# A change to a kernel

A Trainium2 kernel in raw Bass. Each change is traced through the code before it is run; then its result is given, and at the end why.

## The inputs

From the reference program:

~~~python
D_MODEL = 1024
BATCH = 1
SEQ = 1024
DEPTH = 1
DEC_BATCH = 8
DEC_SEQ = 1
PAST_LEN = 8192
PAGE_SIZE = 128
RWKV_HEAD_DIM = 64
RWKV_HEADS = D_MODEL // RWKV_HEAD_DIM
RWKV_WIDTH = RWKV_HEADS * RWKV_HEAD_DIM
LORA_DECAY = max(32, int(round(1.8 * D_MODEL ** 0.5 / 32)) * 32)
LORA_ICLR = max(32, int(round(1.8 * D_MODEL ** 0.5 / 32)) * 32)
LORA_VRES = max(32, int(round(1.3 * D_MODEL ** 0.5 / 32)) * 32)
RWKV_GN_EPS = 64e-5
GLA_HEADS = 4
GLA_KEY_WIDTH = D_MODEL // 2
GLA_VAL_WIDTH = D_MODEL
GLA_DK = GLA_KEY_WIDTH // GLA_HEADS
GLA_DV = GLA_VAL_WIDTH // GLA_HEADS
GLA_GATE_RANK = 16
GLA_GATE_NORMALIZER = 16.0
GLA_CHUNK = 64
GLA_NORM_EPS = 1e-5
FFN_HIDDEN = ((((8 * D_MODEL + 2) // 3) + 255) // 256) * 256
NORM_EPS = 1e-6
SHIFT_SIZES = (RWKV_WIDTH, RWKV_WIDTH, RWKV_WIDTH, LORA_DECAY, LORA_ICLR)
REST_SIZES = (GLA_KEY_WIDTH, GLA_KEY_WIDTH, GLA_VAL_WIDTH, GLA_GATE_RANK, D_MODEL, D_MODEL)
N_SHIFT = sum(SHIFT_SIZES)
def setup_inputs(seed: int = 0) -> dict:
    key = jax.random.key(seed)
    ks = iter(jax.random.split(key, 40))
    f32 = jnp.float32
    def nrm(shape, scale):
        return jax.random.normal(next(ks), shape, f32) * scale
    def unif(shape, lo, hi):
        return jax.random.uniform(next(ks), shape, f32, lo, hi)
    L, Lv, D = DEPTH, DEPTH - 1, D_MODEL
    return {
        'x_prompt': nrm((BATCH, SEQ, D), 1.0),
        'x_sample': nrm((DEC_BATCH, DEC_SEQ, D), 1.0),
        'state_shift': nrm((L, DEC_BATCH, D), 1.0),
        'state_wkv': nrm((L, DEC_BATCH, RWKV_HEADS, RWKV_HEAD_DIM, RWKV_HEAD_DIM), 0.05),
        'state_gla': nrm((L, DEC_BATCH, GLA_HEADS, GLA_DK, GLA_DV), 0.05),
        'norm_mix': 1.0 + nrm((L, D), 0.05),
        'w_in': nrm((L, D, N_IN), D ** -0.5),
        'mu_shift': unif((L, N_SHIFT), 0.0, 1.0),
        'rwkv_w0': unif((L, RWKV_WIDTH), -6.0, -1.0),
        'rwkv_w2': nrm((L, LORA_DECAY, RWKV_WIDTH), 0.5 * LORA_DECAY ** -0.5),
        'rwkv_a0': nrm((L, RWKV_WIDTH), 0.1),
        'rwkv_a2': nrm((L, LORA_ICLR, RWKV_WIDTH), 0.5 * LORA_ICLR ** -0.5),
        'rwkv_k_k': 0.85 + nrm((L, RWKV_WIDTH), 0.05),
        'rwkv_k_a': 1.0 + nrm((L, RWKV_WIDTH), 0.05),
        'rwkv_r_k': nrm((L, RWKV_HEADS, RWKV_HEAD_DIM), 0.1),
        'rwkv_lnx_g': 1.0 + nrm((L, RWKV_WIDTH), 0.05),
        'rwkv_lnx_b': nrm((L, RWKV_WIDTH), 0.01),
        'vres_w1': nrm((Lv, D, LORA_VRES), D ** -0.5),
        'vres_mu': unif((Lv, LORA_VRES), 0.0, 1.0),
        'vres_w2': nrm((Lv, LORA_VRES, RWKV_WIDTH), 0.5 * LORA_VRES ** -0.5),
        'vres_v0': nrm((Lv, RWKV_WIDTH), 0.1),
        'gla_a2': nrm((L, GLA_GATE_RANK, GLA_KEY_WIDTH), GLA_GATE_RANK ** -0.5),
        'gla_ab': nrm((L, GLA_KEY_WIDTH), 0.01),
        'gla_norm_g': 1.0 + nrm((L, GLA_DV), 0.05),
        'w_o': nrm((L, D, D), D ** -0.5),
        'norm_ffn': 1.0 + nrm((L, D), 0.05),
        'ffn_w_gu': nrm((L, D, 2 * FFN_HIDDEN), D ** -0.5),
        'ffn_w_down': nrm((L, FFN_HIDDEN, D), FFN_HIDDEN ** -0.5),
        'norm_final': 1.0 + nrm((D,), 0.05),
    }
def setup_inputs(seed=0):
    import zlib
    import numpy as np
    out = dict(_drawn_inputs(seed))
    spreads = {}
    factors = {'rwkv_lnx_b': 8.0, 'gla_ab': 8.0}
    for name, (base, spread) in spreads.items():
        noise = np.random.default_rng([zlib.crc32(name.encode()), seed]).standard_normal(out[name].shape)
        drawn = base * np.exp(spread * noise) if base else spread * noise
        out[name] = jnp.asarray(drawn.astype(out[name].dtype))
    for name, factor in factors.items():
        out[name] = (out[name] * factor).astype(out[name].dtype)
    return out
~~~

## The kernel

This version passes the check below. Parts that the changes do not touch are left out, as marked.

~~~python
from contextlib import ExitStack
# ... lines 2 to 7 stand in the diff
AX_X = mybir.AxisListType.X
P = 128
D = 1024
KT = D // P
T = 1024
NS = 8
TS = T + NS
XC = T + 2 * NS
HD = 64
NP = D // P
# ... lines 18 to 22 left out
VT = DV // P
CG = 128
NG = T // CG
F = 2816
FT = F // P
# ... lines 28 to 34 left out
TB = [(0, 344), (344, 344), (688, 344)]
PB = [(0, 342), (342, 342), (684, 340)]
LEVELS = [2, 4, 8, 16, 32]
C_ONES, C_BONES, C_ID, C_IDS, C_NIDS = 0, 128, 256, 384, 448
# ... lines 39 to 44 left out
C_DELTA = C_CAUSAL + 128
C_EPS = C_DELTA + NS
NCONST = C_EPS + 3
# ... lines 48 to 51 left out
W_LORA = 4096
WP = 4224
G_Q, G_K, G_V, G_B = 0, 1024, 2048, 4096
WG = 6144
# ... lines 56 to 61 stand in the diff
            return ctx.enter_context(nc.semaphore(name))
        def at(off, *dims):
            n = 1
            for d in dims:
                n *= d
            assert off + n <= 53200
            v = arena[:, off:off + n]
            if len(dims) == 1:
                return v
            names = "abcd"[:len(dims)]
            return v.rearrange("p (" + " ".join(names) + ") -> p " + " ".join(names),
                               **{names[j]: dims[j] for j in range(1, len(dims))})
        XN = at(0, KT, XC)
        MG = at(8320, KT, TS)
        WB = at(16576, WG)
        PAR = at(22720, NP, NPAR)
# ... lines 78 to 82 left out
        SMALL = 23960
        CON = at(24832, NCONST)
        ONES = CON[:, C_ONES:C_ONES + 128]
        BONES = CON[:, C_BONES:C_BONES + 128]
        IDF = CON[:, C_ID:C_ID + 128]
# ... lines 88 to 95 stand in the diff
        N_WLO = at(A0 + 3096, KT, 128)
        N_T0 = at(A0 + 4120, 1 + XC)
        N_WGLO = at(A0 + 5168, KT, 16)
        o = A0
# ... lines 100 to 129 left out
        o = A0
# ... lines 131 to 140 left out
        PPB = [at(aofs + 1024 * j, 8, 2 * CR) for j in range(2)]
        KE = at(take(T), T)
        ldofs = take(TS)
        LD = at(ldofs, TS)
# ... lines 145 to 150 stand in the diff
        GTB = [at(epofs, 8, 2 * CR), at(16576 + WP, 8, 2 * CR)]
        RK = at(take(TS), TS)
        TG = at(take(TS), TS)
        O = at(take(T), T)
# ... lines 155 to 169 left out
        assert max(gla_end, pair_end) <= 53200, (gla_end, pair_end)
        Q_R, Q_KP, Q_V, Q_KK, Q_KA, Q_W = range(6)
        SV = at(SMALL, 6, NP, NS)
        SB = at(SMALL + 384, NP, NS)
        STG = at(SMALL + 448, NP, NS)
# ... lines 175 to 200 stand in the diff
        x_loaded, con_loaded, par_loaded = sem("x_loaded"), sem("con_loaded"), sem("par_loaded")
        lo_w_loaded = sem("lo_w_loaded")
        done = [sem(f"bank{b}_done") for b in range(3)]
        out_of = [sem(f"bank{b}_evacuated") for b in range(3)]
        sq_ready, sq_used, rs_ready, xn_ready = sem("sq_ready"), sem("sq_used"), sem("rs_ready"), sem("xn_ready")
        v_step = sem("vector_step")
# ... lines 207 to 245 left out
        merged = sem("pair_merged")
        pairs_over = sem("pairs_over")
# ... lines 248 to 267 left out
        st_loaded = sem("sample_state_loaded")
        sv_done = sem("sample_values_transposed")
        sv_ready = sem("sample_values_ready")
        pool_step = sem("gpsimd_step")
        sa_step = sem("sample_vector_step")
        so_ready, so_done = sem("sample_out_ready"), sem("sample_out_transposed")
        osq_ready = sem("sample_root_ready")
# ... lines 275 to 292 stand in the diff
        J_GLA, PER_GLA = 3, 6
        J_PAIR, PER_PAIR = J_GLA + GH * PER_GLA, 10
        J_WO = J_PAIR + NP * PER_PAIR
        J_N2 = J_WO + KT + 1
        J_FFN = J_N2
        J_DOWN = J_FFN + 2 * FT
        J_N3 = J_DOWN + KT + 1
# ... lines 300 to 304 left out
        ends = {(job, b): slot(m) for m, (job, b, kt, n) in enumerate(PRODUCTS) if kt == n - 1}
# ... lines 306 to 311 left out
        def _(sp):
# ... lines 313 to 319 left out
            sp.dma_start(GAINS, gains[:, :, :]).then_inc(par_loaded, 16)
            sp.dma_start(MULO[:, 0:1], mu_lo[:, :]).then_inc(par_loaded, 16)
            sp.dma_start(GPAR, glapar[:, :]).then_inc(par_loaded, 16)
            with sp.Fori(0, GH) as h:
                sp.wait_ge(done[2], h * PER_GLA + (J_GLA - 1))
                sp.dma_start(WB, w_gla[h, :, :]).then_inc(gw_loaded, 16)
                sp.dma_start(GA2[0:16, :], w_gla2[h, :, :]).then_inc(gw_loaded, 16)
            sp.wait_ge(done[2], J_PAIR - 1)
            sp.dma_start(WB[:, 0:WP], w_pair[0, :, :]).then_inc(pw, 16)
# ... lines 329 to 364 stand in the diff
            sp.wait_ge(g_stored, 32 * GH)
            sp.wait_ge(s_stored, 16 * NP)
            sp.wait_ge(shift_stored, 16)
            sp.wait_ge(stored, 16 * (1 + KT))
        @block.gpsimd
        def _(pool):
            pool.wait_ge(xn_ready, KT)
            pool.dma_start(shT[:, :, :], XN[:, :, T - 1:TS]).then_inc(shift_stored, 16)
            with pool.Fori(0, GH) as h:
# ... lines 374 to 387 left out
            nc.gpsimd.tensor_tensor(S1, QQ[:, Q_V, :].unsqueeze(2).to_broadcast([P, HD, HD]),
                                    QQ[:, Q_KP, :].unsqueeze(1).to_broadcast([P, HD, HD]), ALU.mult).then_inc(pool_step, 1)
        @block.tensor
        def _(pe):
            def mm(out, lhsT, rhs, start, stop):
                return nc.tensor.matmul(out, lhsT, rhs, start=start, stop=stop)
            def gate(s, value):
                pe.wait_ge(s, value)
                pe.nop(nofuse=True)
# ... lines 397 to 417 left out
            with pe.Fori(0, GH) as h:
# ... lines 419 to 421 left out
                for b, (c0, n) in enumerate(XT):
                    gate(out_of[b], j0)
                    mm(bank[b][:, 0:n], GA2[0:16, :], GLO[0:16, c0:c0 + n], True, True).then_inc(done[b], 1)
# ... lines 425 to 459 left out
                for c in range(NG):
                    gate(g_sp, h * (NG + 1) + (c + 1))
                    mm(bank[4][:, 0:DV], KTM[:, c, :], VTM[:, c, :], True, True).then_inc(g_sps, 1)
# ... lines 463 to 470 left out
                mm(bank[3][0:NS, 0:P], GK_[:, T:TS], IDF, True, True).then_inc(g_kst, 1)
# ... lines 472 to 511 left out
            def chunk_step(i, c, stage):
# ... lines 513 to 519 left out
                if stage == 1:
# ... lines 521 to 523 left out
                    mm(bank[4][:, 0:HD], YB[c // 8][:, c % 8, :], RH, True, True).then_inc(u_done, 1)
# ... lines 525 to 537 left out
            def head_sums(src, blocks, before):
                for b, (c0, n) in enumerate(blocks):
                    gate(out_of[b], before)
                    mm(bank[b][:, 0:n], BONES, src[:, c0:c0 + n], True, True).then_inc(done[b], 1)
# ... lines 542 to 550 left out
            def chunk_products(i, previous):
# ... lines 552 to 589 left out
                for lv in range(len(LEVELS)):
# ... lines 591 to 608 left out
                    for hf in range(2):
# ... lines 610 to 619 left out
                        for c in range(8):
                            cc = 8 * hf + c
                            last = mm(bank[YBANK[hf]][:, c * CR:(c + 1) * CR], PPB[hf][:, c, :], Y[:, cc, :], True, True)
# ... lines 623 to 630 left out
            with pe.Fori(1, NP) as i:
                for s in range(SLOTS):
                    chunk_step(i - 1, s // 3, s % 3)
                    for m in range(len(PRODUCTS)):
                        if slot(m) == s:
                            projection(i, m)
# ... lines 637 to 662 stand in the diff
                    for b, (c0, n) in enumerate(TB):
                        if kt == 0:
                            pe.wait_ge(out_of[b], before)
                        last = mm(bank[b][:, 0:n], ONES, bufs[kt % 2][:, c0:c0 + n], kt == 0, kt == KT - 1)
                        if kt == KT - 1:
                            last.then_inc(done[b], 1)
# ... lines 669 to 693 stand in the diff
            def f(out, in_, func, bias=0.0, scale=1.0):
                return nc.scalar.activation(out, in_, func, bias=bias, scale=scale)
            for kt in range(KT):
                if kt == 0:
# ... lines 698 to 700 left out
                f(N_SQ[kt % 2], XN[:, kt, 0:TS], ACT.Square).then_inc(sq_ready, 1)
            act.wait_ge(con_loaded, 16)
            act.wait_ge(par_loaded, 16 * 5)
            for b, (c0, n) in enumerate(TB):
                act.wait_ge(done[b], J_NORM)
                f(N_RS[:, c0:c0 + n], bank[b][:, 0:n], ACT.Sqrt, EPS[0], 1.0 / D).then_inc(out_of[b], 1)
            for b, (c0, n) in enumerate(XB):
                act.wait_ge(done[b], J_LO)
                f(N_T0[:, 1 + c0:1 + c0 + n], bank[b][:, 0:n], ACT.Copy, scale=MULO[:, 0:1]).then_inc(mu_ready, 1)
            for b, (c0, n) in enumerate(XB):
                act.wait_ge(done[b], J_GLO)
                nc.scalar.copy(GLO[0:16, c0:c0 + n], bank[b][0:16, 0:n]).then_inc(out_of[b], 1)
            act.wait_ge(lo_ready, 1)
            f(LO[0:64, 0:TS], LO[0:64, 0:TS], ACT.Tanh).then_inc(a_step, 1)
            with act.Fori(0, GH) as h:
# ... lines 716 to 721 left out
                f(E0, E0, ACT.Exp, scale=-1.0).then_inc(a_step, 1)
                act.wait_ge(a_step, h + 2)
                f(E0, E0, ACT.Ln, bias=1.0).then_inc(g_ln, 1)
                for vt in range(VT):
                    for b, (c0, n) in enumerate(XT):
                        act.wait_ge(done[b], j0 + (2 + vt))
                        f(TGB[:, vt, c0:c0 + n], bank[b][:, 0:n], ACT.Tanh, scale=0.5).then_inc(out_of[b], 1)
                act.wait_ge(g_scan, h + 1)
                f(EPG, GB, ACT.Exp, scale=1.0 / GATE_NORM).then_inc(g_exp, 1)
                f(EMG, GB, ACT.Exp, scale=-1.0 / GATE_NORM).then_inc(g_exp, 1)
                f(GDM, GDE, ACT.Exp, scale=1.0 / GATE_NORM).then_inc(g_exp, 1)
                f(GAS, LA[:, T:TS], ACT.Exp, scale=1.0 / GATE_NORM).then_inc(g_exp, 1)
                for tt in range(9):
                    rows = P if tt < 8 else NS
                    act.wait_ge(g_vps, h * 9 + (tt + 1))
                    nc.scalar.copy(VTM[0:rows, tt, :], bank[3 + tt % 2][0:rows, 0:DV]).then_inc(g_v, 1)
                for q in range(2):
                    act.wait_ge(g_kt, h * 2 + (q + 1))
                    nc.scalar.copy(KTM[:, 4 * q:4 * q + 4, :].rearrange("p a b -> p (a b)"), bank[5][:, :]).then_inc(g_ktm, 1)
                for c in range(NG):
                    act.wait_ge(g_sp, h * (NG + 1) + (c + 1))
                    f(SF, SP[c % 2], ACT.Copy, scale=GF[:, c:c + 1]).then_inc(g_sf, 1)
# ... lines 744 to 747 left out
                nc.scalar.copy(GKS[0:NS, :], bank[3][0:NS, 0:P]).then_inc(g_ksm, 1)
                act.wait_ge(g_os, h + 1)
                nc.scalar.copy(OG[:, :, T:TS], bank[6][:, 0:VT * NS].rearrange("p (a b) -> p a b", b=NS)).then_inc(g_og, 1)
                act.wait_ge(g_og, h * (NG + 1) + NG + 1)
                f(GSQ, OG, ACT.Square).then_inc(g_sq, 1)
                for b, (c0, n) in enumerate(TB):
                    act.wait_ge(done[b], j0 + 6)
                    f(E0[:, c0:c0 + n], bank[b][:, 0:n], ACT.Sqrt, EPS[2], 1.0 / DV).then_inc(out_of[b], 1)
            def first_phase(i, s):
                j0 = base(i)
                def tanh(dst, job, b, bias):
                    c0, n = XT[b]
                    act.wait_ge(done[b], j0 + JOB[job])
                    f(dst[:, c0:c0 + n], bank[b][:, 0:n], ACT.Tanh, CUR[:, bias:bias + 1], 0.5).then_inc(out_of[b], 1)
                def mix(job, b, mu):
# ... lines 763 to 766 left out
                    f(T0[:, 1 + c0:1 + c0 + n], bank[b][:, 0:n], ACT.Copy, scale=CUR[:, mu:mu + 1]).then_inc(mu_ready, 1)
                def squares_of_k():
                    act.wait_ge(out_of[2], j0 + 3)
                    f(EM, K, ACT.Square, scale=CUR[:, P_KK:P_KK + 1]).then_inc(ksq, 1)
                def root(b):
                    c0, n = TB[b]
                    act.wait_ge(done[b], j0 + JOB["N"])
                    f(EM[:, c0:c0 + n], bank[b][:, 0:n], ACT.Sqrt).then_inc(out_of[b], 1)
                def decays():
                    act.wait_ge(ldr, i + 1)
                    f(EP[:, :, 1:65], B.rearrange("p (c t) -> p c t", t=CR), ACT.Exp).then_inc(ept, 1)
                    f(SV[:, Q_W, i, :], LD[:, T:TS], ACT.Exp).then_inc(ept, 1)
                def inverse_decays():
                    act.wait_ge(kk_ready, i + 1)
                    f(EM[:, 0:T], B, ACT.Exp, scale=-1.0).then_inc(ept, 1)
# ... lines 782 to 797 left out
            def chunk_side(i, s):
                c = s // 3
                if s % 3 == 0:
                    act.wait_ge(s_ready, i * (NC + 1) + (c + 1))
                    f(SD, SS[c % 2], ACT.Copy, scale=DC[:, c:c + 1]).then_inc(s_scaled, 1)
                if s % 3 == 2 and c % 8 == 7:
                    act.wait_ge(o_done, i * NC + (c + 1))
                    nc.scalar.copy(O[:, (c - 7) * CR:(c + 1) * CR], bank[6 + c // 8][:, :]).then_inc(o_ready, 1)
            def norm_square(i, job):
                act.wait_ge(out_of[2], job)
                f(EM[:, 0:T], O, ACT.Square).then_inc(var_sq, 1)
            def norm_root(i, job):
                for b, (c0, n) in enumerate(PB):
                    act.wait_ge(done[b], job)
                    f(EM[:, c0:c0 + n], bank[b][:, 0:n], ACT.Sqrt, EPS[1], 1.0 / HD).then_inc(out_of[b], 1)
            def second_phase(i, previous):
# ... lines 814 to 825 left out
                for lv in range(len(LEVELS) + 1):
                    for hf in range(2):
                        act.wait_ge(inv_yr, i * 11 + (1 if lv == 0 else 2 * lv + hf))
                        for e in range(2):
                            r = slice(64 * e, 64 * e + 64)
                            nc.scalar.copy(YB[hf][r, :, r], Y[r, 8 * hf:8 * hf + 8, :]).then_inc(inv_yb, 1)
                    for b, (c0, n) in enumerate(XT):
                        if lv != (3, 4, 4)[b]:
                            continue
                        if previous and b == 0:
                            act.wait_ge(merged, i)
                        act.wait_ge(done[b], job + 1)
                        f(TG[:, c0:c0 + n], bank[b][:, 0:n], ACT.Tanh, scale=0.5).then_inc(out_of[b], 1)
# ... lines 839 to 842 left out
            with act.Fori(1, NP) as i:
                act.wait_ge(p_start, i + 1)
                for s in range(SLOTS):
                    chunk_side(i - 1, s)
                    first_phase(i, s)
                first_phase(i, SLOTS)
# ... lines 849 to 885 stand in the diff
            steps = [0]
            def step(ins):
                ins.then_inc(v_step, 1)
                steps[0] += 1
                dve.wait_ge(v_step, steps[0])
            def loop_step(i, per):
# ... lines 892 to 896 left out
                def end(passes):
                    assert n[0] == per, n[0]
# ... lines 899 to 917 left out
            def shift(dst, t0, rest, ready, job):
                for b, (c0, n) in enumerate(XB):
                    dve.wait_ge(mu_ready, ready(b))
                    m = min(n, T - c0)
                    ins = V_.scalar_tensor_tensor(dst[:, c0:c0 + m], bank[b][:, 0:m], rest, t0[:, c0:c0 + m],
                                                  ALU.mult, ALU.add)
                    if b == 2:
                        ins = V_.scalar_tensor_tensor(dst[:, T:TS], bank[b][:, T - c0:TS - c0], rest,
# ... lines 926 to 934 left out
            with dve.Fori(0, GH) as h:
# ... lines 936 to 949 left out
                V_.tensor_tensor(B3, B3, each(GDE, CG), ALU.subtract).then_inc(g_scan, 1)
# ... lines 951 to 954 left out
                for b, (c0, n) in enumerate(XT):
                    dve.wait_ge(done[b], j0 + 4)
                    m = min(n, T - c0)
                    ins = V_.tensor_tensor(GK_[:, c0:c0 + m], bank[b][:, 0:m], EMG[:, c0:c0 + m], ALU.mult)
# ... lines 959 to 961 left out
                for b, (c0, n) in enumerate(XT):
                    dve.wait_ge(done[b], j0 + 5)
                    m = min(n, T - c0)
                    ins = V_.scalar_tensor_tensor(GQ_[:, c0:c0 + m], bank[b][:, 0:m], DK ** -0.5, EPG[:, c0:c0 + m],
# ... lines 966 to 1005 left out
            def first_phase(i, s, st):
# ... lines 1007 to 1018 left out
                def shift_block(dst, job, b, rest):
# ... lines 1020 to 1022 left out
                    ins = V_.scalar_tensor_tensor(dst[:, c0:c0 + m], bank[b][:, 0:m], par1(rest), T0[:, c0:c0 + m],
                                                  ALU.mult, ALU.add)
                    if b == 2:
                        ins = V_.scalar_tensor_tensor(dst[:, T:TS], bank[b][:, T - c0:TS - c0], par1(rest),
# ... lines 1027 to 1085 left out
            def merge(i, job, part, st):
# ... lines 1087 to 1094 left out
                if part == 4:
# ... lines 1096 to 1098 left out
                    V_.tensor_tensor(MG[:, i, 0:T], MG[:, i, 0:T], O, ALU.add).then_inc(merged, 1)
            def second_phase(i, previous, st):
# ... lines 1101 to 1128 left out
                V_.tensor_tensor(X_, over(IDS, NC), X_, ALU.subtract).then_inc(inv_xr, 1)
                V_.tensor_tensor(Y, over(IDS, NC), Y, ALU.subtract).then_inc(inv_yr, 1)
                for lv in range(len(LEVELS)):
# ... lines 1132 to 1142 left out
                    for hf in range(2):
                        cs = slice(8 * hf, 8 * hf + 8)
                        if lv < len(LEVELS) - 1:
                            dve.wait_ge(inv_xd, i * 8 + (2 * lv + hf + 1))
                            V_.tensor_tensor(X_[:, cs, :], X_[:, cs, :],
                                             bank[5 + hf][:, :].rearrange("p (c t) -> p c t", t=CR),
                                             ALU.subtract).then_inc(inv_xr, 1)
                        dve.wait_ge(inv_yd, i * 10 + (2 * lv + hf + 1))
                        V_.tensor_tensor(Y[:, cs, :], Y[:, cs, :],
                                         bank[YBANK[hf]][:, :].rearrange("p (c t) -> p c t", t=CR),
                                         ALU.subtract).then_inc(inv_yr, 1)
# ... lines 1154 to 1169 left out
            for s in range(SLOTS + 1):
                first_phase(0, s, step)
            second_phase(0, False, step)
            with dve.Fori(1, NP) as i:
# ... lines 1174 to 1180 left out
                end(NP - 1)
            for s in range(SLOTS):
                chunk_side(NP - 1, s)
            centre(NP - 1, J_WO - 1, step)
            for part in range(5):
                merge(NP - 1, J_WO, part, step)
# ... lines 1187 to 1192 stand in the diff
                return QQ[:, q, :]
            step(V_.tensor_tensor(S2, S0, over(vec(Q_KK), HD), ALU.mult))
            step(V_.tensor_reduce(SA, S2, AX_X, ALU.add))
            step(V_.tensor_tensor(S2, each(SA, HD), over(vec(Q_KA), HD), ALU.mult))
            step(V_.tensor_tensor(S0, S0, over(vec(Q_W), HD), ALU.mult))
            step(V_.tensor_tensor(S0, S0, S2, ALU.subtract))
            dve.wait_ge(pool_step, 1)
            V_.tensor_tensor(S0, S0, S1, ALU.add).then_inc(state_new, 1)
            dve.wait_ge(state_new, 1)
            step(V_.tensor_tensor(S2, S0, over(vec(Q_R), HD), ALU.mult))
            step(V_.tensor_reduce(OO, S2, AX_X, ALU.add))
            step(V_.tensor_reduce(ST[:, 0:1], OO, AX_X, ALU.add))
            step(V_.tensor_scalar(ST[:, 1:2], ST[:, 0:1], 1.0 / HD, None, ALU.mult))
            step(V_.tensor_scalar(OO, OO, ST[:, 1:2], None, ALU.subtract))
            step(V_.tensor_tensor(OSQ, OO, OO, ALU.mult))
            V_.tensor_reduce(ST[:, 3:4], OSQ, AX_X, ALU.add).then_inc(sa_step, 1)
            dve.wait_ge(osq_ready, 1)
            step(V_.reciprocal(ST[:, 5:6], ST[:, 4:5]))
            for e in range(2):
                V_.tensor_scalar(O2[0:64, e * HD:(e + 1) * HD], OO[64 * e:64 * e + 64, :],
                                 ST[64 * e:64 * e + 64, 5:6], None, ALU.mult).then_inc(so_ready, 1)
            dve.wait_ge(a_step, 2 + GH)
            step(V_.tensor_tensor(SO, SO, each(PAR[:, :, P_LNG], NS), ALU.mult))
            step(V_.tensor_tensor(SO, SO, each(PAR[:, :, P_LNB], NS), ALU.add))
# ... lines 1217 to 1248 stand in the diff
def constants():
    import numpy as np
    c = np.zeros((P, NCONST), np.float32)
    t = np.arange(P) % HD
    j = np.arange(CR)
    eye = np.eye(HD, dtype=np.float32)
    c[:, C_ONES:C_ONES + 128] = 1
    c[:, C_BONES:C_BONES + 128] = np.arange(P)[:, None] // HD == np.arange(P)[None] // HD
    c[:, C_ID:C_ID + 128] = np.eye(P)
# ... lines 1258 to 1262 left out
    head = (np.arange(P)[:, None] // HD == np.arange(P)[None] // HD)
# ... lines 1264 to 1269 left out
    for n, m in enumerate(LEVELS):
        off = (t[:, None] // (2 * m) == j[None] // (2 * m)) & (t[:, None] // m > j[None] // m)
# ... lines 1272 to 1315 left out
        "w_o": np.stack([tiles(a["w_o"][0], m * 128, 128) for m in range(KT)]),
        "w_gu": np.stack([np.concatenate([tiles(wgu, f * 128, 128), tiles(wgu, F + f * 128, 128)], 1)
                          for f in range(FT)]),
        "w_d": np.stack([tiles(wd, m * 128, 128) for m in range(KT)]),
# ... lines 1320 to 1337 left out
~~~

## The check

Each version is built for the chip and then run in the instruction-level simulator with its race detector on. The run must end, and the outputs must be finite and agree with the reference within bounds. A version can fail by a data race, a semaphore race, a deadlock, NaN or inf, wrong values, a read of memory that it has not written, or a refusal by the build. The simulator fills memory that was never written with NaN and refuses most reads of bytes that still belong to an earlier tile.

## Change 1, to the kernel above

~~~diff
--- before.py
+++ after.py
@@ -2,6 +2,7 @@
 import concourse.bass as bass
 from concourse import mybir
 F32 = mybir.dt.float32
+F32R = mybir.dt.float32r
 I32 = mybir.dt.int32
 ACT = mybir.ActivationFunctionType
 ALU = mybir.AluOpType
@@ -56,6 +57,22 @@
 def hybrid_step(nc, xT, prevT, gains, consts, w_lo, w_glo, mu_lo, w_gla, w_gla2, glapar, w_pair, par,
                 gla_s, wkv_s, w_o, w_gu, w_d, yT, shT, wkvp, glap, wkvs, glas):
     with ExitStack() as ctx:
+        def rounded(name, off, n):
+            with ExitStack() as below:
+                if off:
+                    below.enter_context(nc.sbuf_tensor(name + "_below", [P, off], F32))
+                return below.enter_context(nc.sbuf_tensor(name, [P, n], F32R))
+        A0 = 24832 + NCONST + 3 * KT
+        A0 += -A0 % 8
+        WOUT, WFFN = A0 + 8264, 24832 + C_BONES
+        MGHR = [rounded(f"merged_high{kt}", kt * TS, TS) for kt in range(KT)]
+        MGLR = [rounded(f"merged_low{kt}", 8320 + kt * TS, TS) for kt in range(KT)]
+        WOHR = [rounded(f"wo_high{j}", WOUT + 1024 * j, D) for j in range(2)]
+        WOLR = [rounded(f"wo_low{j}", WOUT + 2048 + 1024 * j, D) for j in range(2)]
+        XHR = MGHR
+        XLR = [rounded(f"x_low{kt}", 8256 + kt * TS, TS) for kt in range(KT)]
+        WGHR = [rounded(f"gate_up_high{q}", WFFN + 2048 * q, D) for q in range(2)]
+        WGLR = [rounded(f"gate_up_low{q}", WFFN + 2048 * q + 1024, D) for q in range(2)]
         arena = ctx.enter_context(nc.sbuf_tensor("arena", [P, 53200], F32))
         bank = [ctx.enter_context(nc.psum_tensor(f"bank{n}", [P, 512], F32)) for n in range(8)]
         def sem(name):
@@ -88,8 +105,6 @@
         IDS = CON[:, C_IDS:C_IDS + 64]
         NIDS = CON[:, C_NIDS:C_NIDS + 64]
         GAINS = at(24832 + NCONST, 3, KT)
-        A0 = 24832 + NCONST + 3 * KT
-        A0 += -A0 % 8
         EPS = [CON[:, C_EPS + j:C_EPS + j + 1] for j in range(3)]
         N_SQ = [at(A0 + 1032 * j, TS) for j in range(2)]
         N_RS = at(A0 + 2064, TS)
@@ -145,6 +160,7 @@
         B = at(ldofs, T)
         PP = at(ldofs, NC, CR)
         KP = at(take(TS), TS)
+        KP_END = o
         EM = at(take(TS), TS)
         epofs = take(NC * 65)
         EP = at(epofs, NC, 65)
@@ -175,26 +191,36 @@
         SO = at(SMALL + 512, NP, NS)
         SM_END = SMALL + 576
         assert SM_END <= 24832
-        s_ = A0
-        S0 = at(s_, HD, HD)
-        S1 = at(s_ + 4096, HD, HD)
-        S2 = at(s_ + 8192, HD, HD)
-        QQ = at(s_ + 12288, 6, HD)
-        SA = at(s_ + 12672, HD)
-        OO = at(s_ + 12736, HD)
-        ST = at(s_ + 12800, 8)
-        O2 = at(s_ + 12808, 2 * HD)
-        OSQ = at(s_ + 12936, HD)
-        XN2 = at(0, KT, TS)
+        S0 = at(16576, HD, HD)
+        S1 = at(A0 + 4096, HD, HD)
+        S2 = at(A0, HD, HD)
+        s_ = 16576 + 4096
+        QQ = at(s_, 6, HD)
+        SA = at(s_ + 384, HD)
+        OO = at(s_ + 448, HD)
+        ST = at(s_ + 512, 8)
+        O2 = at(s_ + 520, 2 * HD)
+        OSQ = at(s_ + 648, HD)
+        assert s_ + 712 <= 22720 and KP_END >= A0 + 8192
+        MGH = at(0, KT, TS)
+        assert KP_END == WOUT
+        f_ = WOUT
+        WOH = [at(f_ + 1024 * j, KT, 128) for j in range(2)]
+        WOL = [at(f_ + 2048 + 1024 * j, KT, 128) for j in range(2)]
+        F_SQ = [at(f_ + 4096 + 1032 * j, TS) for j in range(2)]
+        F_RS = at(f_ + 6160, TS)
+        XH = at(0, KT, TS)
+        XL = at(8256, KT, TS)
         H = at(16576, KT, TS)
-        f_ = A0
-        WO = [at(f_ + 1024 * j, KT, 128) for j in range(2)]
-        F_SQ = [at(f_ + 2048 + 1032 * j, TS) for j in range(2)]
-        F_RS = at(8320 + 6912, TS)
-        WGU = [at(8320 + 2048 * j, 2, KT, 128) for j in range(2)]
+        w_ = WFFN
+        WGH = [at(w_ + 2048 * j, KT, 128) for j in range(2)]
+        WGL = [at(w_ + 2048 * j + 1024, KT, 128) for j in range(2)]
+        assert C_BONES + 4096 <= C_EPS and C_ONES + 128 <= C_BONES
         f0 = A0
         ACTV = at(f0, FT, TS)
         assert f0 + FT * TS <= 53200, f0
+        KH = FT // 2
+        WD0 = [at(w_ + 2048 * j, KH, 128) for j in range(2)]
         WD = [at(8320 + 4096, FT, 128), at(8320, FT, 128)]
         Y_SQ = [at(1032 * j, TS) for j in range(2)]
         Y_RS = at(2064, TS)
@@ -275,18 +301,15 @@
         mg_ready = sem("merged_ready")
         h_loaded = sem("h_loaded")
         wo_loaded = [sem(f"wo_loaded{j}") for j in range(2)]
-        wo_used = sem("wo_used")
-        h_ready = sem("h_ready")
-        sq2, sq2_used, rs2 = sem("ffn_square_ready"), sem("ffn_square_used"), sem("ffn_root_ready")
-        xn2_ready = sem("ffn_input_ready")
+        mg_hi, mg_lo = sem("merged_high_ready"), sem("merged_low_ready")
+        wo_hi, wo_lo = sem("wo_high_ready"), sem("wo_low_ready")
+        sq2, sq2_used = sem("ffn_square_ready"), sem("ffn_square_used")
+        xn2_ready, x_hi, x_lo = sem("ffn_input_ready"), sem("ffn_input_high_ready"), sem("ffn_input_low_ready")
         gu_loaded = [sem(f"gate_up_loaded{j}") for j in range(2)]
-        gu_used = sem("gate_up_used")
-        silu_ready = sem("silu_ready")
-        act_ready = sem("activations_ready")
+        gu_hi, gu_lo = sem("gate_up_high_ready"), sem("gate_up_low_ready")
+        wd0_loaded = [sem(f"first_down_loaded{j}") for j in range(2)]
         wd_loaded = [sem(f"down_loaded{j}") for j in range(2)]
-        wd_used = sem("down_used")
-        y_ready = sem("h_final_ready")
-        sq3, sq3_used, rs3 = sem("final_square_ready"), sem("final_square_used"), sem("final_root_ready")
+        sq3, sq3_used = sem("final_square_ready"), sem("final_square_used")
         yn_ready = sem("y_ready")
         stored, shift_stored = sem("stored"), sem("shift_stored")
         J_NORM, J_LO, J_GLO = 1, 2, 3
@@ -329,36 +352,37 @@
             with sp.Fori(1, NP) as i:
                 sp.wait_ge(done[2], i * PER_PAIR + (J_PAIR - 3))
                 sp.dma_start(WB[:, 0:WP], w_pair[i, :, :]).then_inc(pw, 16)
+            sp.wait_ge(done[2], J_WO - 3)
+            sp.dma_start(S0.rearrange("p a b -> p (a b)"), wkv_s[:, :]).then_inc(st_loaded, 16)
             sp.wait_ge(pairs_over, 1)
-            sp.dma_start(S0.rearrange("p a b -> p (a b)"), wkv_s[:, :]).then_inc(st_loaded, 16)
+            for m in range(2):
+                sp.dma_start(WOL[m], w_o[m, :, :].rearrange("p (k n) -> p k n", n=128)).then_inc(wo_loaded[m], 16)
             sp.wait_ge(state_new, 1)
             sp.dma_start(wkvs[:, :], S0.rearrange("p a b -> p (a b)")).then_inc(stored, 16)
             sp.wait_ge(mg_ready, 1)
-            for m in range(2):
-                sp.dma_start(WO[m], w_o[m, :, :].rearrange("p (k n) -> p k n", n=128)).then_inc(wo_loaded[m], 16)
+            sp.wait_ge(stored, 16)
             for kt in range(KT):
                 sp.dma_start(H[:, kt, :], xT[kt, :, :]).then_inc(h_loaded, 16)
+            for q in range(2):
+                sp.dma_start(WGL[q].rearrange("p k n -> p (k n)"), w_gu[0, :, q * D:(q + 1) * D]).then_inc(gu_loaded[q], 16)
             with sp.Fori(0, KT // 2 - 1) as g:
                 for j in range(2):
                     sp.wait_ge(done[2], g * 2 + (J_WO + 1 + j))
-                    sp.dma_start(WO[j], w_o[g * 2 + (2 + j), :, :].rearrange("p (k n) -> p k n", n=128)
+                    sp.dma_start(WOL[j], w_o[g * 2 + (2 + j), :, :].rearrange("p (k n) -> p k n", n=128)
                                  ).then_inc(wo_loaded[j], 16)
-            sp.wait_ge(done[2], J_WO + KT)
+            with sp.Fori(1, FT) as ft:
+                for q in range(2):
+                    sp.wait_ge(done[2], ft * 2 + (J_FFN - 1 + q))
+                    sp.dma_start(WGL[q].rearrange("p k n -> p (k n)"), w_gu[ft, :, q * D:(q + 1) * D]
+                                 ).then_inc(gu_loaded[q], 16)
             for j in range(2):
-                sp.dma_start(WGU[j].rearrange("p a k n -> p (a k n)"), w_gu[j, :, :]).then_inc(gu_loaded[j], 16)
-            with sp.Fori(0, FT // 2 - 1) as g:
-                for j in range(2):
-                    sp.wait_ge(done[2], g * 4 + (J_FFN + 2 + 2 * j))
-                    sp.dma_start(WGU[j].rearrange("p a k n -> p (a k n)"), w_gu[g * 2 + (2 + j), :, :]
-                                 ).then_inc(gu_loaded[j], 16)
-            sp.dma_start(WD[0].rearrange("p k n -> p (k n)"), w_d[0, :, :]).then_inc(wd_loaded[0], 16)
-            sp.wait_ge(done[2], J_DOWN)
-            sp.dma_start(WD[1].rearrange("p k n -> p (k n)"), w_d[1, :, :]).then_inc(wd_loaded[1], 16)
-            with sp.Fori(0, KT // 2 - 1) as g:
-                for j in range(2):
-                    sp.wait_ge(done[2], g * 2 + (J_DOWN + 1 + j))
-                    sp.dma_start(WD[j].rearrange("p k n -> p (k n)"), w_d[g * 2 + (2 + j), :, :]
-                                 ).then_inc(wd_loaded[j], 16)
+                sp.wait_ge(done[2], J_DOWN - 1 + j)
+                sp.dma_start(WD0[j].rearrange("p k n -> p (k n)"), w_d[0, :, j * KH * P:(j + 1) * KH * P]
+                             ).then_inc(wd0_loaded[j], 16)
+            for m in range(1, KT):
+                if m > 2:
+                    sp.wait_ge(done[2], J_DOWN + m - 1)
+                sp.dma_start(WD[m % 2].rearrange("p k n -> p (k n)"), w_d[m, :, :]).then_inc(wd_loaded[m % 2], 16)
             for kt in range(KT):
                 sp.wait_ge(yn_ready, kt + 1)
                 sp.dma_start(yT[kt, :, :], H[:, kt, :]).then_inc(stored, 16)
@@ -637,26 +661,31 @@
                 chunk_products(i, True)
             for s in range(SLOTS):
                 chunk_step(NP - 1, s // 3, s % 3)
+            for g in range(3):
+                last = nc.tensor.transpose(bank[3][:, g * P:(g + 1) * P],
+                                           SV[:, 2 * g:2 * g + 2, :, :].rearrange("p a b c -> p (a b c)"), IDF)
+            last.then_inc(sv_done, 1)
             pe.wait_ge(o_ready, 2 * NP)
             head_sums(O, PB, J_WO - 2)
             pe.wait_ge(var_sq, NP)
             head_sums(EM[:, 0:T], PB, J_WO - 1)
-            pe.wait_ge(pairs_over, 1)
-            for g in range(3):
-                last = nc.tensor.transpose(bank[3][:, g * P:(g + 1) * P],
-                                           SV[:, 2 * g:2 * g + 2, :, :].rearrange("p a b c -> p (a b c)"), IDF)
-            last.then_inc(sv_done, 1)
             pe.wait_ge(so_ready, 2)
             mm(bank[4][:, 0:64], O2[0:64, :], CON[0:64, C_ID:C_ID + 64], True, True).then_inc(so_done, 1)
-            pe.wait_ge(mg_ready, 1)
+            def split_products(b, n, wh, wl, xh, xl, c0):
+                for kt in range(KT):
+                    hi = wh[:, kt * P:kt * P + P]
+                    xs = [x[kt][:, c0:c0 + n] for x in (xh, xl)]
+                    mm(bank[b][:, 0:n], hi, xs[0], kt == 0, False)
+                    mm(bank[b][:, 0:n], hi, xs[1], False, False)
+                    last = mm(bank[b][:, 0:n], wl[:, kt * P:kt * P + P], xs[0], False, kt == KT - 1)
+                last.then_inc(done[b], 1)
+            pe.wait_ge(mg_lo, 2 * KT)
             with pe.Fori(0, KT // 2) as g:
                 for j in range(2):
-                    gate(wo_loaded[j], g * 16 + 16)
+                    gate(wo_lo, g * 2 + (j + 1))
                     for b, (c0, n) in enumerate(TB):
                         gate(out_of[b], g * 2 + (J_WO + j))
-                        for kt in range(KT):
-                            last = mm(bank[b][:, 0:n], WO[j][:, kt, :], MG[:, kt, c0:c0 + n], kt == 0, kt == KT - 1)
-                        last.then_inc(done[b], 1)
+                        split_products(b, n, WOHR[j], WOLR[j], MGHR, MGLR, c0)
             def mean_square(sq, used, bufs, before):
                 for kt in range(KT):
                     pe.wait_ge(sq, kt + 1)
@@ -669,25 +698,34 @@
                         elif b == 2:
                             last.then_inc(used, 1)
             mean_square(sq2, sq2_used, F_SQ, J_N2 - 1)
-            pe.wait_ge(xn2_ready, KT)
-            with pe.Fori(0, FT // 2) as g:
-                for j in range(2):
-                    gate(gu_loaded[j], g * 16 + 16)
-                    for q in range(2):
-                        for b, (c0, n) in enumerate(TB):
-                            gate(out_of[b], g * 4 + (J_FFN + 2 * j + q))
-                            for kt in range(KT):
-                                last = mm(bank[b][:, 0:n],
-                                          WGU[j][:, q, kt, :], XN2[:, kt, c0:c0 + n], kt == 0, kt == KT - 1)
-                            last.then_inc(done[b], 1)
-            with pe.Fori(0, KT // 2) as g:
-                for j in range(2):
-                    gate(wd_loaded[j], g * 16 + 16)
+            pe.wait_ge(x_lo, KT)
+            with pe.Fori(0, FT) as ft:
+                for q in range(2):
+                    gate(gu_lo, ft * 2 + (q + 1))
                     for b, (c0, n) in enumerate(TB):
-                        gate(out_of[b], g * 2 + (J_DOWN + j))
-                        for kt in range(FT):
-                            last = mm(bank[b][:, 0:n], WD[j][:, kt, :], ACTV[:, kt, c0:c0 + n], kt == 0, kt == FT - 1)
+                        gate(out_of[b], ft * 2 + (J_FFN + q))
+                        split_products(b, n, WGHR[q], WGLR[q], XHR, XLR, c0)
+            for j in range(2):
+                pe.wait_ge(wd0_loaded[j], 16)
+                for b, (c0, n) in enumerate(TB):
+                    if j == 0:
+                        pe.wait_ge(out_of[b], J_DOWN)
+                    for kt in range(KH):
+                        last = mm(bank[b][:, 0:n], WD0[j][:, kt, :], ACTV[:, j * KH + kt, c0:c0 + n],
+                                  j + kt == 0, j == 1 and kt == KH - 1)
+                    if j == 1:
                         last.then_inc(done[b], 1)
+            def down(m, odd, loads):
+                gate(wd_loaded[odd], loads)
+                for b, (c0, n) in enumerate(TB):
+                    gate(out_of[b], m + J_DOWN)
+                    for kt in range(FT):
+                        last = mm(bank[b][:, 0:n], WD[odd][:, kt, :], ACTV[:, kt, c0:c0 + n], kt == 0, kt == FT - 1)
+                    last.then_inc(done[b], 1)
+            with pe.Fori(0, KT // 2 - 1) as g:
+                down(g * 2 + 1, 1, g * 16 + 16)
+                down(g * 2 + 2, 0, g * 16 + 16)
+            down(KT - 1, 1, 16 * (KT // 2))
             mean_square(sq3, sq3_used, Y_SQ, J_N3 - 1)
         @block.scalar
         def _(act):
@@ -849,37 +887,67 @@
                 second_phase(i, True)
             for s in range(SLOTS):
                 chunk_side(NP - 1, s)
-            norm_square(NP, J_WO - 1)
-            norm_root(NP, J_WO)
             act.wait_ge(sv_done, 1)
             for g in range(3):
                 for q in range(2):
                     for e in range(2):
                         nc.scalar.copy(QQ[64 * e:64 * e + 64, 2 * g + q, :],
                                        bank[3][64 * q:64 * q + 64, g * P + 64 * e:g * P + 64 * e + 64]).then_inc(sv_ready, 1)
+            norm_square(NP, J_WO - 1)
+            norm_root(NP, J_WO)
+            act.wait_ge(merged, NP)
+            for kt in range(KT):
+                nc.scalar.copy(MGHR[kt][:, 0:T], MG[:, kt, 0:T]).then_inc(mg_hi, 1)
             act.wait_ge(sa_step, 1)
             f(ST[:, 4:5], ST[:, 3:4], ACT.Sqrt, EPS[1], 1.0 / HD).then_inc(osq_ready, 1)
             act.wait_ge(so_done, 1)
             nc.scalar.copy(SO.rearrange("p a b -> p (a b)"), bank[4][:, 0:64]).then_inc(a_step, 1)
-            def squares(bufs, ready, used, job):
-                for kt in range(KT):
-                    act.wait_ge(out_of[2], job + kt + 1)
-                    if kt >= 2:
-                        act.wait_ge(used, kt - 1)
-                    f(bufs[kt % 2], H[:, kt, :], ACT.Square).then_inc(ready, 1)
-            def roots(dst, job):
+            def wo_high(m):
+                act.wait_ge(wo_loaded[m % 2], 16 * (m // 2 + 1))
+                nc.scalar.copy(WOHR[m % 2][:, :], WOL[m % 2].rearrange("p k n -> p (k n)")).then_inc(wo_hi, 1)
+            wo_high(0)
+            wo_high(1)
+            act.wait_ge(mg_ready, 1)
+            for kt in range(KT):
+                nc.scalar.copy(MGHR[kt][:, T:TS], MG[:, kt, T:TS]).then_inc(mg_hi, 1)
+            def squares(bufs, ready, used, job, kt):
+                act.wait_ge(out_of[2], job + kt + 1)
+                if kt >= 2:
+                    act.wait_ge(used, kt - 1)
+                f(bufs[kt % 2], H[:, kt, :], ACT.Square).then_inc(ready, 1)
+            def inverse_roots(dst, job):
                 for b, (c0, n) in enumerate(TB):
                     act.wait_ge(done[b], job)
-                    f(dst[:, c0:c0 + n], bank[b][:, 0:n], ACT.Sqrt, EPS[0], 1.0 / D).then_inc(out_of[b], 1)
-            squares(F_SQ, sq2, sq2_used, J_WO)
-            roots(F_RS, J_N2)
-            with act.Fori(0, FT) as ft:
+                    f(dst[:, c0:c0 + n], bank[b][:, 0:n], ACT.Ln, EPS[0], 1.0 / D).then_inc(out_of[b], 1)
+                for b, (c0, n) in enumerate(TB):
+                    act.wait_ge(out_of[b], job)
+                    f(dst[:, c0:c0 + n], dst[:, c0:c0 + n], ACT.Exp, scale=-0.5).then_inc(rs_ready, 1)
+            for kt in range(KT):
+                if kt + 2 < KT:
+                    wo_high(kt + 2)
+                squares(F_SQ, sq2, sq2_used, J_WO, kt)
+            inverse_roots(F_RS, J_N2)
+            def gate_up_high(ft, q):
+                act.wait_ge(gu_loaded[q], ft * 16 + 16)
+                nc.scalar.copy(WGHR[q][:, :], WGL[q].rearrange("p k n -> p (k n)")).then_inc(gu_hi, 1)
+            def silu(ft):
                 for b, (c0, n) in enumerate(TB):
                     act.wait_ge(done[b], ft * 2 + (J_FFN + 1))
                     f(ACTV[:, ft, c0:c0 + n], bank[b][:, 0:n], ACT.Silu).then_inc(out_of[b], 1)
+            gate_up_high(0, 0)
+            for kt in range(KT):
+                act.wait_ge(xn2_ready, kt + 1)
+                nc.scalar.copy(XHR[kt][:, :], XL[:, kt, :]).then_inc(x_hi, 1)
+            with act.Fori(0, FT - 1) as ft:
+                gate_up_high(ft, 1)
+                silu(ft)
+                gate_up_high(ft + 1, 0)
+            gate_up_high(FT - 1, 1)
+            silu(FT - 1)
             act.wait_ge(done[2], J_DOWN)
-            squares(Y_SQ, sq3, sq3_used, J_DOWN)
-            roots(Y_RS, J_N3)
+            for kt in range(KT):
+                squares(Y_SQ, sq3, sq3_used, J_DOWN, kt)
+            inverse_roots(Y_RS, J_N3)
         @block.vector
         def _(dve):
             V_ = nc.vector
@@ -1187,6 +1255,10 @@
             dve.wait_ge(s_stored, 16 * NP)
             dve.wait_ge(merged, NP)
             V_.memset(ST, 0.0).then_inc(pairs_over, 1)
+            for kt in range(KT):
+                dve.wait_ge(mg_hi, kt + 1)
+                V_.tensor_tensor(MGLR[kt][:, 0:T], MG[:, kt, 0:T], MGH[:, kt, 0:T],
+                                 ALU.subtract).then_inc(mg_lo, 1)
             dve.wait_ge(sv_ready, 12)
             dve.wait_ge(st_loaded, 16)
             def vec(q):
@@ -1217,32 +1289,50 @@
             step(V_.tensor_tensor(SO, SO, SB, ALU.add))
             step(V_.scalar_tensor_tensor(SO, STG, 1.0, SO, ALU.add, ALU.mult))
             V_.tensor_tensor(MG[:, :, T:TS], MG[:, :, T:TS], SO, ALU.add).then_inc(mg_ready, 1)
+            for kt in range(KT):
+                dve.wait_ge(mg_hi, KT + kt + 1)
+                V_.tensor_tensor(MGLR[kt][:, T:TS], MG[:, kt, T:TS], MGH[:, kt, T:TS], ALU.subtract).then_inc(mg_lo, 1)
+            def wo_low(m):
+                dve.wait_ge(wo_hi, m + 1)
+                V_.tensor_tensor(WOLR[m % 2][:, :], WOL[m % 2].rearrange("p k n -> p (k n)"), WOH[m % 2].rearrange("p k n -> p (k n)"), ALU.subtract).then_inc(wo_lo, 1)
+            wo_low(0)
             dve.wait_ge(h_loaded, 16 * KT)
-            with dve.Fori(0, KT) as m:
+            for m in range(KT):
+                if m + 1 < KT:
+                    wo_low(m + 1)
                 for b, (c0, n) in enumerate(TB):
                     dve.wait_ge(done[b], m + (J_WO + 1))
                     V_.scalar_tensor_tensor(H[:, m, c0:c0 + n], bank[b][:, 0:n], 0.5, H[:, m, c0:c0 + n],
                                             ALU.mult, ALU.add).then_inc(out_of[b], 1)
-            for b in range(3):
-                dve.wait_ge(out_of[b], J_N2)
-            step(V_.reciprocal(F_RS, F_RS))
-            for kt in range(KT):
-                V_.scalar_tensor_tensor(XN2[:, kt, :], H[:, kt, :], GAINS[:, 1, kt:kt + 1], F_RS,
-                                        ALU.mult, ALU.mult).then_inc(xn2_ready, 1)
-            with dve.Fori(0, FT) as ft:
+            def gate_up_low(job, q):
+                dve.wait_ge(gu_hi, job + 1)
+                V_.tensor_tensor(WGLR[q][:, :], WGL[q].rearrange("p k n -> p (k n)"), WGH[q].rearrange("p k n -> p (k n)"), ALU.subtract).then_inc(gu_lo, 1)
+            def up(ft):
                 for b, (c0, n) in enumerate(TB):
                     dve.wait_ge(out_of[b], ft * 2 + (J_FFN + 1))
                     dve.wait_ge(done[b], ft * 2 + (J_FFN + 2))
                     V_.tensor_tensor(ACTV[:, ft, c0:c0 + n], bank[b][:, 0:n], ACTV[:, ft, c0:c0 + n],
                                      ALU.mult).then_inc(out_of[b], 1)
+            dve.wait_ge(rs_ready, 3)
+            for kt in range(KT):
+                V_.scalar_tensor_tensor(XL[:, kt, :], H[:, kt, :], GAINS[:, 1, kt:kt + 1], F_RS,
+                                        ALU.mult, ALU.mult).then_inc(xn2_ready, 1)
+            for kt in range(KT):
+                dve.wait_ge(x_hi, kt + 1)
+                V_.tensor_tensor(XLR[kt][:, :], XL[:, kt, :], XH[:, kt, :], ALU.subtract).then_inc(x_lo, 1)
+            gate_up_low(0, 0)
+            with dve.Fori(0, FT - 1) as ft:
+                gate_up_low(ft * 2 + 1, 1)
+                gate_up_low(ft * 2 + 2, 0)
+                up(ft)
+            gate_up_low(2 * FT - 1, 1)
+            up(FT - 1)
             with dve.Fori(0, KT) as m:
                 for b, (c0, n) in enumerate(TB):
                     dve.wait_ge(done[b], m + (J_DOWN + 1))
                     V_.tensor_tensor(H[:, m, c0:c0 + n], bank[b][:, 0:n], H[:, m, c0:c0 + n],
                                      ALU.add).then_inc(out_of[b], 1)
-            for b in range(3):
-                dve.wait_ge(out_of[b], J_N3)
-            step(V_.reciprocal(Y_RS, Y_RS))
+            dve.wait_ge(rs_ready, 6)
             for kt in range(KT):
                 V_.scalar_tensor_tensor(H[:, kt, :], H[:, kt, :], GAINS[:, 2, kt:kt + 1], Y_RS,
                                         ALU.mult, ALU.mult).then_inc(yn_ready, 1)
~~~

### Trace

1. Hunks in order.
 - Header: adds `F32R`.
 - `rounded`: named F32R tensors placed at offsets inside the later `arena`. MGHR is at 0, MGLR at 8320, WOHR/WOLR at `WOUT`, XLR at 8256, WGHR/WGLR at `WFFN`.
 - A0 is moved up, and `KP_END` is recorded.
 - Sample buffers: S0 moves to 16576, S2 to A0, and QQ, SA, OO, ST, O2, OSQ to 20672 onward. New views are MGH, WOH/WOL, XH/XL, WGH/WGL, WD0; F_SQ and F_RS move.
 - Semaphores: hi/lo pairs are added, unused-looking ones dropped, and `rs_ready` is given work.
 - SP: S0 is loaded earlier; the `w_o`, `w_gu` and `w_d` schedules are new.
 - PE: sample transposes into bank 3 move ahead of the last head sums; three-product splits arrive; the first down block comes in two halves.
 - ACT: QQ copies move earlier; rounding copies; Ln/Exp roots.
 - DVE: subtractions that form the low parts; reciprocals are removed.

2. Do the F32R names coincide with the arena views? `below` frees its tensors, so `arena` then starts at the same base. MGHR[kt] at kt*1032 equals row kt of `MGH = at(0, KT, TS)`, and MGLR[kt] at 8320+kt*1032 is MG's own row. WOHR, WOLR, WGHR, WGLR and XLR match WOH, WOL, WGH, WGL and XL likewise. Every byte offset is a multiple of 32 (1032*4 = 129*32, and A0 is rounded to 8 words). The names agree by address, if the allocator is a stack that returns to its base, which the use assumes.

3. Operands. Both matmul operands are F32R, written by an ACT copy or a DVE subtract with an F32R output, so both are rounded by their producer. n is 344, under the Trainium skill's one-bank limit in its PSUM page (512 fp32), and bank b receives only its own group: `kt == 0` opens it on the first matmul, and the last carries stop. Closed.

4. In-place low parts: does MGLR destroy MG before MGHR is copied? ACT waits `merged, NP` and copies row kt with `mg_hi`; DVE waits `mg_hi, kt + 1` and subtracts. Columns T:TS stay as MG until `mg_ready`, then ACT copies 8 more (mg_hi 9..16), and DVE waits `KT + kt + 1`. mg_lo ends at 16 and PE waits `2 * KT`. Closed.

5. MGHR overwrites XN. PE's projection reads are finished: ACT waited on later jobs. The `shT` store reads XN as well, with `shift_stored` awaited in the printed lines only at SP's end. The former XN2 write overlapped the same bytes; what orders that store is not printed. The new write is earlier, so this remains a small open risk.

6. S0 at 16576..20672 replaces WB. SP waits `done[2], J_WO - 3`, which is the in-loop wait i*10 + J_PAIR - 3 at i = 8, so the last `w_pair` read is finished. GTB[1] begins at 16576+4224 = 20800, above S0. QQ at 20672..21056 does overlap GTB[1] and the end of WB, but ACT writes it after `sv_done`, which sits behind all PE chunk steps, and matmuls complete in program order by the TensorE page. ST's memset follows `merged`. Closed.

7. The transposes lost `pe.wait_ge(pairs_over, 1)`. Is SV written? Q_W is written by ACT's `decays` for pair 7, in an earlier loop trip than the chunk steps PE has passed; the other SV writers are not printed. Bank 3's last chunk-step reader is likewise in left-out lines 1027 to 1085. Nothing printed shows an unread result there.

8. Pool writes S1 at A0+4096..A0+8192. `sv_ready` no longer implies `pairs_over`, so a pool wait on `sv_ready` alone would let S1 land while DVE is still merging. The waits before that instruction are in left-out lines 374 to 387. Where V lies is also left out. This cannot be decided on the printed text; it is the largest open risk.

9. WOL loads follow `pairs_over`, after DVE waited `s_stored` and `merged`, so RK, TG, EM and EP are dead. `KP_END == WOUT` puts WOH above S1 and S2 (ends A0+8192). H loads wait `mg_ready` and `stored, 16`, so QQ, PAR and SMALL are dead; pool's QQ read is behind `pool_step`, PE's O2 read behind `so_done` and `a_step`. WFFN covers BONES and IDF, whose last user is the `so_done` matmul. Closed.

10. The w_o loop. Trip m=0: wo_hi 1, wo_lo 1, PE products, done J_WO+1. SP reloads WOL[0] on that value; ACT `wo_high(2)` waits wo_loaded[0] 32; DVE m=0 does `wo_low(1)` (wo_hi 2, already made), evacuates, and at m=1 `wo_low(2)` waits wo_hi 3, made by ACT before `squares(0)`. At m=6, `wo_low(7)` needs wo_hi 8, made at ACT's kt=5 after wo_loaded[1] reaches 64. No cycle; each load follows the PE product that read its slot.

11. Roots. ACT's Ln raises out_of[b] to J_N2, and its own wait on that value precedes Exp. `rs_ready` counts 3, then 6. Earlier use of `rs_ready`? The printed first norm signals through out_of, and sibling names rs2 and rs3 were deleted with no use removed; no printed increment disturbs it.

12. FFN. gu_hi order is (0,0)=1, (0,1)=2, (1,0)=3. DVE at ft waits 2ft+2 and 2ft+3; ACT makes the latter after `silu(ft)`, and `up(ft)` comes next. PE job (ft,1) needs gu_lo 2ft+2 and silu's out_of; job (ft+1,0) needs up's out_of. Loads: q=0 waits J_FFN+2ft-1, the end of job (ft-1,0); q=1 waits J_FFN+2ft, the end of (ft-1,1). At ft=21 the tail needs gu_hi 44 = 2*FT. XL over MGLR is written after all w_o products were evacuated. ACTV rows 13 and 14 cover F_RS, last read before x_lo. Closed.

13. Down. WD0[0] spans WFFN..+1408, loaded after done J_DOWN-1; WD0[1] at +2048 after J_DOWN. WD[1] (8320..11136) and WD[0] (12416..15232) lie in XL, dead at J_DOWN. m=3 waits J_DOWN+2, the end of m=1. Counts: odd 16, 32, 48 and finally 64; even 16, 32, 48. The half-split keeps each bank's group open from j=0 to j=1 and increments done once. ACTV columns are covered by out_of J_DOWN for each bank. `stored` totals 16*9, as awaited.

14. Forecast. All printed counts and overlaps close. The riskiest access is the early QQ write over GTB[1], closed by `act.wait_ge(sv_done, 1)` after PE's chunk steps. What remains is a possible race for S1, bank 3 or XN, resting on waits left out. A pass is more likely than a race.

Verdict before the run: it passes the check (chance of passing: 67 in 100).

### Result

The version read memory that it had not written, or went out of bounds.

~~~text
RuntimeError: Attempt to read data for sbuf tensor arena (id: 69) accessed memory that's potentially conflicting with
  - merged_high0 (line 64, 
~~~

## Trying a fix

The message refuses a read made through `arena` (id 69) of bytes that conflict with `merged_high0`, created at line 64 inside `rounded`; it is cut after that number. Step 2 proved only that the addresses agree. ACT writes row 0, words 0 to 1023, through `MGHR[0]`, so the simulator counts those bytes as that tensor's. After `mg_hi` reaches 1, DVE forms `MGLR[0]` and reads the same words as `MGH[:, kt, 0:T]`, a view of `arena`. The change introduced this pair. The repair has to read each rounded value through the tensor that wrote it; the `F32R` name gives the same address and value, and PE uses it already. The same slip stands for `MGH` at `T:TS`, `WOH`, `XH` and `WGH`, so all five subtractions are mended.

~~~diff
--- before.py
+++ after.py
@@ -1258,5 +1258,5 @@
             for kt in range(KT):
                 dve.wait_ge(mg_hi, kt + 1)
-                V_.tensor_tensor(MGLR[kt][:, 0:T], MG[:, kt, 0:T], MGH[:, kt, 0:T],
+                V_.tensor_tensor(MGLR[kt][:, 0:T], MG[:, kt, 0:T], MGHR[kt][:, 0:T],
                                  ALU.subtract).then_inc(mg_lo, 1)
             dve.wait_ge(sv_ready, 12)
@@ -1292,8 +1292,8 @@
             for kt in range(KT):
                 dve.wait_ge(mg_hi, KT + kt + 1)
-                V_.tensor_tensor(MGLR[kt][:, T:TS], MG[:, kt, T:TS], MGH[:, kt, T:TS], ALU.subtract).then_inc(mg_lo, 1)
+                V_.tensor_tensor(MGLR[kt][:, T:TS], MG[:, kt, T:TS], MGHR[kt][:, T:TS], ALU.subtract).then_inc(mg_lo, 1)
             def wo_low(m):
                 dve.wait_ge(wo_hi, m + 1)
-                V_.tensor_tensor(WOLR[m % 2][:, :], WOL[m % 2].rearrange("p k n -> p (k n)"), WOH[m % 2].rearrange("p k n -> p (k n)"), ALU.subtract).then_inc(wo_lo, 1)
+                V_.tensor_tensor(WOLR[m % 2][:, :], WOL[m % 2].rearrange("p k n -> p (k n)"), WOHR[m % 2][:, :], ALU.subtract).then_inc(wo_lo, 1)
             wo_low(0)
             dve.wait_ge(h_loaded, 16 * KT)
@@ -1307,5 +1307,5 @@
             def gate_up_low(job, q):
                 dve.wait_ge(gu_hi, job + 1)
-                V_.tensor_tensor(WGLR[q][:, :], WGL[q].rearrange("p k n -> p (k n)"), WGH[q].rearrange("p k n -> p (k n)"), ALU.subtract).then_inc(gu_lo, 1)
+                V_.tensor_tensor(WGLR[q][:, :], WGL[q].rearrange("p k n -> p (k n)"), WGHR[q][:, :], ALU.subtract).then_inc(gu_lo, 1)
             def up(ft):
                 for b, (c0, n) in enumerate(TB):
@@ -1320,5 +1320,5 @@
             for kt in range(KT):
                 dve.wait_ge(x_hi, kt + 1)
-                V_.tensor_tensor(XLR[kt][:, :], XL[:, kt, :], XH[:, kt, :], ALU.subtract).then_inc(x_lo, 1)
+                V_.tensor_tensor(XLR[kt][:, :], XL[:, kt, :], XHR[kt][:, :], ALU.subtract).then_inc(x_lo, 1)
             gate_up_low(0, 0)
             with dve.Fori(0, FT - 1) as ft:
~~~

Every rounded high part is now read through the tensor that wrote it. The other operands, `MG`, `WOL`, `XL` and `WGL`, are written through `arena` before each read. No address, count or wait moves. The new risk is an `F32R` input beside an `F32` one in a DVE subtraction. The first fault may also have hidden a race on S1 or bank 3, whose ordering rests on left-out lines. A pass is somewhat more likely than not. Chance of passing: 66 in 100.

The patched version deadlocked.

~~~text
DeadlockException: Deadlock detected!
simulate(): machine quiescent with 19 timeline(s) still parked — deadlock:
  core 0 I-3206: parked on SemWait { wait: SyncWait { sync_type: semaphore, id: 201, ant_name: Some("wo_low_ready"), wait_mode: sem_ge_reg, wait_value: None, wait_reg: Some("PE_tmp_3203") }, receive_overhead_ns: 12 }
  core 0 I-4512: parked on SemWait { wait: SyncWait { sync_type: semaphore, id: 203, ant_name: Some("ffn_square_used"), wait_mode: sem_ge_imm, wait_value: Some(1), wait_reg: None }, receive_overhead_ns: 8 }
  core 0 I-4514: parked on DeviceAcquire { device: Engine { engine: Activation, component: WAIT_STAGE }, role: OTHER, parts: DeviceParts { mask: 65535, mode: 0 } }
  core 0 I-4516: parked on DeviceAcquire { device: Engine { engine: Activation, component: WAIT_STAGE }, role: OTHER, parts: DeviceParts { mask: 65535, mode: 0 } }
[cut]
~~~

### A second try, on top of the first

The run shows that the refused read is gone; a deadlock that it hid now shows. I-3206 is PE in `gate(wo_lo, ...)`, id 201. I-4512 waits for `ffn_square_used`, id 203, to reach 1: the `sq2_used` wait of `squares` at `kt` 2. The message is cut after ACT's queued instructions. By then ACT has run `wo_high` for blocks 0 to 4, so `wo_lo` stops at 5, while PE needs 6 for block 5. Only `mean_square` raises `sq2_used`, and PE reaches it after all eight blocks. The change put `wo_high(kt + 2)` and `squares` into one loop; step 10 missed this wait. The repair has to issue every `wo_high` before a square can wait for PE. `Y_SQ` has the same wait, but no down product needs later ACT work.

~~~diff
--- before.py
+++ after.py
@@ -923,7 +923,7 @@
                     act.wait_ge(out_of[b], job)
                     f(dst[:, c0:c0 + n], dst[:, c0:c0 + n], ACT.Exp, scale=-0.5).then_inc(rs_ready, 1)
-            for kt in range(KT):
-                if kt + 2 < KT:
-                    wo_high(kt + 2)
+            for m in range(2, KT):
+                wo_high(m)
+            for kt in range(KT):
                 squares(F_SQ, sq2, sq2_used, J_WO, kt)
             inverse_roots(F_RS, J_N2)
~~~

ACT now rounds blocks 2 to 7 one by one, each after its load, which waits for the product that read the slot two blocks earlier. DVE evacuates without any square, so `wo_lo` reaches 8 and PE comes to `mean_square`. The totals of `wo_hi` and `sq2` stay the same, and no address moves. What remains is a fault in the later phases, or a race that the simulator reports only at the end; the printed FFN and down counts close. Chance of passing: 80 in 100.

The patched version passed the check.

The pass confirms both causes: reading through the writer's name ended the refusal, and issuing the `wo_high` calls first cures the deadlock. The five renamed reads leave the program as it was, and no run tested each alone. The patched version was not run on a chip. It gives up an overlap: even `squares` at `kt` 0 now waits for block 7's weights. `squares` 0 and 1 never wait for `sq2_used`, so they could stay between the `wo_high` calls.

## Why change 1 failed

Two rules decide the case. The first is the check's own: most reads of bytes that still belong to another tensor are refused. Before the change the printed SBUF views were all cut from one `arena`, so ownership among them never changed. Both names of each rounded part have the same word offset, and `dve.wait_ge(mg_hi, kt + 1)` orders write before read, so a chip would likely fetch the intended bytes there: only the checker objects.

The second rule is that an engine's queue runs in order, so a wait holds back all that follows it in that queue, including work on which the wait's own signal depends. Before the change no `w_o` product needed work that ACT issues after its copy into `SO`: PE took `WO[j]` straight from its load and DVE evacuated the banks, so ACT could stand in `squares` until `mean_square` came. The rounding copies made PE depend on ACT in that phase. A chip's waits would close the same cycle.

The trace in hindsight. Step 2 stopped short. Its addresses hold, but it closed on "The names agree by address" and never asked under which name each byte was last written and next read. Step 4 had the deciding pair in hand and closed it on the `mg_hi` and `mg_lo` counts alone. The check's sentence on bytes that still belong to an earlier tile, with `MGHR` made by `rounded` and `MGH` made by `at`, showed the fault before the run. Steps 10 and 12 passed the same pattern in `wo_low` and `gate_up_low` by counting semaphores.

Step 10 was also false in its "No cycle". It checked `wo_hi` and the loads but left out `act.wait_ge(used, kt - 1)` inside `squares`. ACT stands there from kt = 2, and so never reaches the kt = 5 at which the step has `wo_hi` 8 made. A list of every wait in ACT's loop, each with the place in PE's order that satisfies it, would have shown `mean_square` behind all eight blocks.

Step 14 was then false in saying that all printed counts and overlaps close, and in leaving only possible races for S1, bank 3 or XN. The patched version passes without touching the lines behind those open risks of steps 5, 7 and 8. The printed counts in steps 11 to 13 hold on recount.

To carry over. When a change lays separately named tensors over one arena, follow each byte by name as well as by address and semaphore: a result written through the new tensor is to be read through that tensor, since this simulator refuses most reads through another. When it also gives an engine new work that another engine needs, check every wait ahead of that work in its queue: none may depend on what the other engine does only after receiving it.
